# Transformer layer: top-256 attention, window pooling, gated feed-forward

A Trainium2 kernel in Tile, and a series of changes to it. Each change is traced through the code, then its result is given.

The kernel runs one layer over 1024 tokens of width 1024: index scores, a per-query search for the 256th largest score, attention and window pooling, an output projection, normalization and a gated feed-forward. The search is written as two generators, one counting on ScalarE and one on VectorE, whose steps `fill` and `need` place between other instructions by modelled queue clocks. The gate and up matmuls of the feed-forward use seven block products per 2x2 split; raw weight sets arrive by DMA in the two `SETS` buffers, and `make_block` splits them into high and low halves in the seven-slot `RING`. SBUF buffers are named word ranges of fixed areas, and many names cover the same words, so correctness rests on the order in which the code reads and writes them, from which the framework derives its semaphores. PSUM is shared by four one-bank `psA` tiles and two two-bank `psB` tiles.

## The inputs

The reference program's inputs, by name, type and shape:

~~~text
x: float32 [1, 1024, 1024]
c: float32 [1, 1024]
w_mod: float32 [1, 1024, 6144]
b_mod: float32 [1, 6144]
w_in: float32 [1, 1024, 2632]
w_pool: float32 [1, 4, 128, 128]
pool_scale: float32 [1, 512]
w_o: float32 [1, 1024, 1024]
ln1_g: float32 [1, 1024]
ln1_b: float32 [1, 1024]
w_gate: float32 [1, 1024, 2816]
w_up: float32 [1, 1024, 2816]
w_down: float32 [1, 2816, 1024]
ln2_g: float32 [1, 1024]
ln2_b: float32 [1, 1024]
~~~

## The kernel

This version passes the check below. Parts that the changes do not touch are left out, as marked.

~~~python
import math
from contextlib import ExitStack
import numpy as np
import concourse.bass as bass
import concourse.tile as tile
from concourse import mybir
from concourse.masks import make_identity
from concourse._compat import with_exitstack
F32 = mybir.dt.float32
F32R = mybir.dt.float32r
I32 = mybir.dt.int32
I16 = mybir.dt.int16
U16 = mybir.dt.uint16
BF16 = mybir.dt.bfloat16
AF = mybir.ActivationFunctionType
ALU = mybir.AluOpType
P = 128
S = 1024
D = 1024
NT = S // P
KT = D // P
NH = 8
HD = 64
TOPK = 256
FF = 2816
NFP = FF // P // 2
ALPHA = 2.0 ** 0.25
LN_EPS = 1e-5
WINDOWS = (2, 4, 8, 16)
BIG = 1.0e30
NEG = -3.0e38
NOT_TAKEN = -(2.0 ** 100)
SHARE_A = 0.5
SHARE_V = 0.7
TILES_A = [4, 3, 2]
TILES_V = [7, 6, 5]
PIN = "VAG"
W_POOL = (1, 3)
AHEAD = 2
Q_AT = ((1, 0), (2, 0))
WARM = 66
SLACK = {"V": 0.5, "A": 0.5}
SYNC = 0.1
UPDATE = "G"
POOL_AT = 3
LEAD = 6
REGION_G = (2, 6)
MULT_G = (0, 2, 3)
def f_(ap):
    return ap.bitcast(F32)
class Times:
    GRAIN = 64
    def __init__(self):
        self.sbuf = [np.zeros(4096), np.full(4096, " "), np.zeros(4096), np.full(4096, " ")]
        self.psum, self.prev = {}, {}
        self.dma = 0.0
        self.fill = None
    def place(self, ap):
        if ap.name in self.prev or ap.name in self.psum:
            p = self.psum.setdefault(ap.name, [np.zeros(2), np.full(2, " "), np.zeros(2), np.full(2, " ")])
            o = ap.offset % 1024
            return p, slice(o // 512, (o + ap.shape[-1] - 1) // 512 + 1) if len(ap.shape) == 2 else slice(0, 2)
        rng = getattr(ap.tensor, "manual_sbuf_range", None)
        if rng is None:
# ... lines 65 to 68 left out
        hi = lo
        for st, n in dims[1:]:
            if st < 0:
                lo += st * (n - 1)
            else:
                hi += st * (n - 1)
        g = self.GRAIN
        return self.sbuf, slice((rng[0] + es * lo) // g, (rng[0] + es * hi) // g + 1)
    def ready(self, q, outs, ins):
        t = 0.0
        for aps, kinds in ((outs, (0, 2)), (ins, (0,))):
            for ap in aps:
                if (p := self.place(ap)) is not None:
                    for k in kinds:
                        t = max(t, (p[0][k][p[1]] + SYNC * (p[0][k + 1][p[1]] != q)).max())
                    old = self.prev.get(ap.name)
                    if k == 2 and old in self.psum:
                        t = max(t, self.psum[old][2].max() + SYNC)
        return t
    def done(self, q, outs, ins, t):
        for aps, k in ((ins, 2), (outs, 0)):
            for ap in aps:
                if (p := self.place(ap)) is not None:
                    p[0][k][p[1]] = np.maximum(p[0][k][p[1]], t) if k else t
                    p[0][k + 1][p[1]] = q
class Queue:
    def __init__(self, tc, eng, name, pinned, times):
        self.tc, self.eng, self.name, self.pinned, self.times, self.t = tc, eng, name, pinned, times, 0.0
    def cost(self, op, out, k):
# ... lines 98 to 102 left out
        if self.name == "A":
            return max(0.19, 0.05 + n * 0.00088) + (0.09 if "accum_out" in k else 0)
        if self.name == "G":
            return 0.12 + n * (0.00225 if op == "tensor_tensor" else 0.00125)
        if out.dtype in (BF16, I16, U16) and op in ("tensor_scalar", "tensor_tensor", "tensor_copy"):
            return 0.07 + n * (0.00065 if "accum_out" in k or op == "tensor_tensor" else 0.0003)
        return 0.07 + n * (0.00053 if op == "tensor_scalar" else 0.00106)
    def __getattr__(self, op):
        f = getattr(self.eng, op)
        def call(*a, **k):
            tm = self.times
            aps = [x for x in list(a) + list(k.values()) if hasattr(x, "tensor")]
            outs = aps[:1] + ([k["accum_out"]] if "accum_out" in k else []) + ([a[-1]] if op == "tensor_tensor_reduce" else [])
            ins = aps[1:]
            if self.name == "S":
# ... lines 118 to 139 left out
):
    nc = tc.nc
    pinned, times = set(), Times()
    V, A, G, T, SP = (Queue(tc, e, n, pinned, times) for e, n in
# ... lines 144 to 149 left out
    nc.alloc_sbuf_tensor("arena", [P, (at - nc.sbuf_base) // 4], F32)
    ps2 = ctx.enter_context(tc.tile_pool(name="ps2", bufs=2, space=bass.MemoryType.PSUM))
    ps1 = ctx.enter_context(tc.tile_pool(name="ps1", bufs=4, space=bass.MemoryType.PSUM))
    def buf(where, off, n, name, dt=F32):
        return nc.alloc_sbuf_tensor_at(f"{name}_{where}{off}", [P, n], dt, offset=area[where] + 4 * off).ap()
    n_ps = [0]
    ps_ring = {"ps1": [], "ps2": []}
    def ps_tile(pool, tag, n, depth, nm):
        n_ps[0] += 1
        t = pool.tile([P, n], F32, tag=tag, name=f"{nm}_{n_ps[0]}")
        ring = ps_ring[tag]
        times.prev[t[:, 0:n].name] = ring[-depth] if len(ring) >= depth else None
        ring.append(t[:, 0:n].name)
        return t
    def psA(nm="pa"):
        return ps_tile(ps1, "ps1", 512, 4, nm)
    def psB(nm="pb"):
        return ps_tile(ps2, "ps2", 1024, 2, nm)
    def dump(name, ap, r=False):
        if dbg is not None and name in dbg:
            SP.dma_start(dbg[name], ap)
    hT = [buf("H", k * 2048, 2048, "hT", F32R) for k in range(KT)]
    WS = [buf("W", k * 2048, 2048, "ws", F32R) for k in range(4)]
    RAW = [buf("R", i * 1024, 1024, "raw") for i in range(3)]
    GR = buf("G", 0, 1024, "gr")
    XS = buf("X", 0, 4224, "score")
    C = buf("C", 0, 768, "const")
    att, atm = buf("C", 768, 256, "att"), buf("C", 1024, 256, "atm")
    co = [0]
    def const(n):
        a = C[:, co[0] : co[0] + n]
        co[0] += n
        assert co[0] <= 768
        return a
# ... lines 184 to 203 left out
    def raw_slot():
        n_raw[0] += 1
        return RAW[(n_raw[0] - 1) % 3]
    def split(dst, raw, n, lo_eng=None):
        A.activation(dst[:, 0:n], raw, AF.Copy)
        (lo_eng or V).tensor_tensor(dst[:, n : 2 * n], raw, f_(dst[:, 0:n]), ALU.subtract)
    def load_w(dst, src, lo_eng=None):
        raw = raw_slot()
        SP.dma_start(raw, src)
        split(dst, raw, 1024, lo_eng)
    def hh(k, lo, t0, n):
        b = 1024 if lo else 0
        return hT[k][:, b + t0 : b + t0 + n]
    def ww(k, lo, c0, n):
        b = (1024 if lo else 0) + (k % 2) * 512
        return WS[k // 2][:, b + c0 : b + c0 + n]
    SPLITS = ((0, 0), (0, 1), (1, 0))
    def mm_k(ps, lhs, rhs, ks):
        for k in ks:
            for m, (a, b) in enumerate(SPLITS):
                T.matmul(ps, lhs(k, a), rhs(k, b), start=(k == 0 and m == 0), stop=(k == KT - 1 and m == 2))
# ... lines 225 to 241 left out
    def wikk(k, lo):
        b = (576 if lo else 0) + k * 72
        return wik[:, b : b + 72]
    def dot(wm, col):
        V.tensor_tensor_reduce(wm, wm, srow, 1.0, 0.0, ALU.mult, ALU.add, col)
# ... lines 247 to 283 left out
    V.tensor_tensor(silc, silc, ccol, ALU.mult)
    def rope(eng, dst, tmp, src, cosv, sinv):
        sv = src.rearrange("p n (two d) -> p n two d", two=2)
        tv = tmp.rearrange("p n (two d) -> p n two d", two=2)
        s4 = sinv.rearrange("p n (two d) -> p n two d", two=2)
        eng.tensor_tensor(tv, sv[:, :, ::-1, :], s4, ALU.mult)
        eng.tensor_tensor(dst, src, cosv, ALU.mult)
        eng.tensor_tensor(dst, dst, tmp, ALU.add)
    def bc(ap, n):
        return ap.unsqueeze(1).to_broadcast([P, n, 64])
    v3 = lambda ap: ap.rearrange("p (n d) -> p n d", d=64)
    def rope_tok(eng, raw, tmp, t):
        rope(eng, v3(raw), v3(tmp), v3(raw), bc(csv[:, t, 0, :], 8), bc(csv[:, t, 1, :], 8))
# ... lines 297 to 304 left out
    def rope_pool(t, pp):
        raw = rbr[:, (n_rb[0] % 3) * 512 : (n_rb[0] % 3) * 512 + 512]
        n_rb[0] += 1
        A.activation(raw, pp, AF.Copy)
        rope_tok(G, raw, ptmp, t)
        return raw
    def proj_pieces(t, w0=0):
        pp = psA("pj")
        def piece(k0):
            return lambda: mm_k(pp, lambda k, a: hh(k, a, t * P, P), lambda k, b: ww(k, b, 0, 512), [k0, k0 + 1])
        return pp, [piece(k0) for k0 in range(0, KT, 2)]
    q_spill = []
    raws = {}
    def q_evac(t, pp):
        q_spill.append((t, rope_pool(t, pp)))
    def q_flush(keep):
        while len(q_spill) > keep:
            t, raw = q_spill.pop(0)
            SP.dma_start(q_d[t], raw)
    def iq_take(i):
        A.activation(iqraw[:, (i - 2) * 512 : (i - 1) * 512], psq[i], AF.Copy)
    def iq_raw(i):
        return iqraw[:, (i - 2) * 512 : (i - 1) * 512]
# ... lines 328 to 330 left out
    MRING = [buf("T", 0, 1024, "modraw"), buf("T", 1024, 1024, "modraw"), buf("X", 6528, 1024, "modraw"),
             buf("V", 7168, 1024, "modraw")]
    n_m = [0]
    def mring():
        n_m[0] += 1
        return MRING[n_m[0] % 4]
    def gate_acc(row, acc, ring, ahead):
        slots = []
        def load(k):
            if k < KT:
                wm = ring()
                SP.dma_start(wm, wmg_in[row, k])
                slots.append(wm)
        for k in range(ahead):
            load(k)
        for k in range(KT):
            load(k + ahead)
            if k == 0:
                V.tensor_scalar(acc, slots[k], silc[:, 0:1], None, ALU.mult)
            else:
                V.scalar_tensor_tensor(acc, slots[k], silc[:, k : k + 1], acc, ALU.mult, ALU.add)
            yield
# ... lines 353 to 355 left out
        def load(u):
            if u < 16:
                wm = mring()
                SP.dma_start(wm, wmc_in[u // 8, u % 8])
                slots.append(wm)
# ... lines 361 to 415 left out
    rrr = buf("K", 4096, 4096, "relu")
    def q_transpose(src):
        pt = psA("qT")
        for pr in range(4):
            T.transpose(pt[:, pr * P : (pr + 1) * P], src[:, pr * P : (pr + 1) * P], ident)
        return pt
# ... lines 422 to 431 left out
    def chunks(n):
        return [(c, min(512, n - c)) for c in range(0, n, 512)]
# ... lines 434 to 455 left out
    def iq_ops(i):
        return qa2[:, (i % 2) * 1024 : (i % 2) * 1024 + 1024], ql2[:, (i % 2) * 512 : (i % 2) * 512 + 512]
# ... lines 458 to 465 left out
    assert o == 4224
    def score(i):
        return XS[:, s_off[i] : s_off[i] + P * (i + 1)]
    n_rr = [0]
    qt = [1, None, []]
    def q_piece():
        if not qt[2]:
            if qt[0] >= NT:
                return
            qt[1], qt[2] = proj_pieces(qt[0])
        qt[2].pop(0)()
        if not qt[2]:
            qpend.append((qt[0], qt[1]))
            qt[0] += 1
    for i in range(2, NT):
        n = P * (i + 1)
        qa, ql = iq_ops(i)
        sc = score(i)
        for pr in range(4):
            pe, po = psB("lg"), psB("lg")
            scores_pair(pe, po, qa, ql, pr, ikE, ikO, n)
            q_piece()
            if pr == 1 and i + 1 < NT:
                nxt = q_transpose(iq_raw(i + 1))
            for e, pp in ((0, pe), (1, po)):
# ... lines 491 to 499 left out
            next(mod_steps, None)
            if pr == 1 and i + 1 < NT:
                q_operands(nxt, *iq_ops(i + 1))
            if pr == 2 and qpend:
                q_flush(1)
                q_evac(*qpend.pop(0))
        dg = sc[:, n - P : n]
        G.affine_select(dg, dg, pattern=[[-1, P]], compare_op=ALU.is_ge, fill=NEG, base=0, channel_multiplier=1)
        dump(f"score{i}", sc)
    kA = buf("X", 4224, 448, "keysA")
    colsA = buf("X", 4672, 128, "colsA")
    junk7 = buf("X", 4800, 512, "junk").bitcast(BF16)
    junks = {7: junk7, 6: buf("X", 6528, 448, "junk").bitcast(BF16), 5: buf("X", 6976, 384, "junk").bitcast(BF16)}
    def junkd(i):
        return junks.get(i, junk7)[:, 0 : P * (i + 1)]
    kD = buf("T", 0, 960, "keysD")
    k4 = buf("T", 960, 320, "keys4")
    k5 = buf("T", 1280, 384, "keys5")
    junkA = buf("T", 1664, 384, "junkA").bitcast(BF16)
    colsD = buf("X", 8576, 64, "colsD")
    keys = {2: kA[:, 0:192], 3: kA[:, 192:448], 4: k4, 5: k5, 6: kD[:, 0:448], 7: kD[:, 448:960]}
    keys = {i: kw.bitcast(I16) for i, kw in keys.items()}
    biased = set()
    def bisect(tiles, cols, on_act):
        nt = len(tiles)
        col = lambda q: cols[:, q * 4 : q * 4 + nt]
        cntc, kp, sg, cand, pr, M, ng, th, ib, thr = (col(q) for q in range(10))
        flip = ib.bitcast(I16)[:, 0:nt]
        kv = {i: keys[i] for i in tiles}
        one = lambda c, m: c[:, m : m + 1]
        w_ = lambda i: (i + 1) / 8
        for m, i in enumerate(tiles):
            yield "V", 1.13 * w_(i)
            V.tensor_scalar(junkd(i), score(i), 0.0, 0.0, ALU.is_ge, ALU.add, accum_out=one(cntc, m))
        yield "V", 0.6
        V.tensor_scalar(pr, cntc, float(TOPK), None, ALU.is_ge)
        V.tensor_scalar(sg, pr, 2.0, -1.0, ALU.mult, ALU.add)
        V.tensor_scalar(flip, pr, 32768.0, -32768.0, ALU.mult, ALU.add)
        for m, i in enumerate(tiles):
            n = P * (i + 1)
            V.tensor_scalar(one(kp, m), one(pr, m), -float(2 * TOPK - 1 - n), -float(n - TOPK + 1), ALU.mult, ALU.add)
        for m, i in enumerate(tiles):
            yield "V", 1.1 * w_(i)
            hv = score(i).bitcast(I16).rearrange("p (n two) -> p n two", two=2)
            V.tensor_tensor(kv[i], hv[:, :, 1], one(flip, m).to_broadcast([P, P * (i + 1)]), ALU.bitwise_xor)
            if on_act:
                V.tensor_scalar(one(thr, m), one(kp, m), -2.0, -float(P * (i + 1)), ALU.mult, ALU.add)
        sum_w = sum(w_(i) for i in tiles)
        def search_v(bits, base, low):
            V.memset(cand, float(1 << (bits - 1)))
            for b in range(bits - 1, -1, -1):
                yield "V", 0.35 + 0.72 * sum_w
                for m, i in enumerate(tiles):
                    dt = U16 if low else I16
                    V.tensor_scalar(junkd(i).bitcast(dt), kv[i].bitcast(dt), one(cand, m), one(base, m),
                                    ALU.is_ge, ALU.add, accum_out=one(cntc, m))
                V.tensor_scalar(pr, cntc, 0.0, float(1 << b), ALU.is_ge, ALU.mult)
                off = -float(1 << (b - 1)) if b > 0 else -1.0
                V.scalar_tensor_tensor(cand, pr, off, cand, ALU.add, ALU.add)
        def search_a(bits, low):
            V.memset(cand, 0.5 - float(1 << (bits - 1)))
            for b in range(bits - 1, -1, -1):
                yield "A", 1.13 * sum_w + 0.18 * nt
                for m, i in enumerate(tiles):
                    A.activation(junkA[:, 0 : P * (i + 1)], kv[i].bitcast(U16 if low else I16), AF.Sign, bias=one(cand, m),
                                 accum_out=one(cntc, m))
                yield UPDATE, 0.5
                half = float(1 << (b - 1)) if b > 0 else 1.0
                if UPDATE == "V":
                    V.tensor_tensor(pr, cntc, thr, ALU.is_ge)
                    V.tensor_scalar(pr, pr, -float(1 << b), half, ALU.mult, ALU.add)
                    V.tensor_tensor(cand, cand, pr, ALU.add)
                else:
                    G.tensor_tensor(pr, cntc, thr, ALU.subtract)
                    G.tensor_scalar(pr, pr, 0.0, -float(1 << b), ALU.is_ge, ALU.mult)
                    G.tensor_scalar(pr, pr, half, 0.0, ALU.add, ALU.add)
                    G.tensor_tensor(cand, cand, pr, ALU.add)
            yield "V", 0.1
            V.tensor_scalar(cand, cand, -1.0, 0.5, ALU.mult, ALU.add)
        yield from (search_a(15, False) if on_act else search_v(15, kp, False))
        V.tensor_copy(M, cand)
        for m, i in enumerate(tiles):
            yield "V", 1.8 * w_(i)
            V.tensor_scalar(junkd(i).bitcast(I16), kv[i], one(M, m), one(kp, m), ALU.is_gt, ALU.add,
                            accum_out=one(ng, m))
            lv = score(i).bitcast(U16).rearrange("p (n two) -> p n two", two=2)
            V.scalar_tensor_tensor(kv[i].bitcast(U16), kv[i], one(M, m), lv[:, :, 0], ALU.is_equal, ALU.mult)
            if on_act:
                V.tensor_scalar(one(thr, m), one(ng, m), -2.0, -float(P * (i + 1)), ALU.mult, ALU.add)
        yield from (search_a(16, True) if on_act else search_v(16, ng, True))
        V.tensor_copy(ib.bitcast(I32), M)
        V.tensor_scalar(ib.bitcast(I32), ib.bitcast(I32), 16, None, ALU.logical_shift_left)
        V.tensor_copy(th.bitcast(I32), cand)
        V.tensor_tensor(th.bitcast(I32), th.bitcast(I32), ib.bitcast(I32), ALU.bitwise_or)
        V.tensor_tensor(M, th, sg, ALU.mult)
        for m, i in enumerate(tiles):
            n = P * (i + 1)
            sc = score(i)
            T1 = one(M, m)
            eq, lt = kv[i].bitcast(BF16), junkd(i)
            yield "V", 1.7 * w_(i) + 0.1
            V.tensor_scalar(eq, sc, T1, None, ALU.is_equal)
            V.tensor_scalar(lt, sc, T1, float(TOPK - n), ALU.is_lt, ALU.add, accum_out=one(ng, m))
            V.tensor_scalar(one(ng, m), one(ng, m), -0.5, None, ALU.add)
            yield "V", 1.6 * w_(i)
            left = sc.bitcast(BF16)[:, 0:n]
            V.tensor_tensor_scan(left[:, ::-1], eq[:, ::-1], eq[:, ::-1], one(ng, m), ALU.add, ALU.bypass)
            V.tensor_scalar(left, left, 0.0, None, ALU.is_lt)
            yield "V", 1.8 * w_(i)
            V.tensor_tensor(eq, eq, left, ALU.mult)
            V.tensor_tensor(lt, lt, eq, ALU.max)
            V.tensor_scalar(sc, lt, NOT_TAKEN, None, ALU.mult)
            dump(f"bias{i}", sc)
            biased.add(i)
    pinned.update(PIN)
    queues = {"V": V, "A": A, "G": G}
    streams = [[T.t, None, bisect(TILES_A, colsA, True)], [T.t, None, bisect(TILES_V, colsD, False)]]
    for st in streams:
        st[1] = next(st[2])
    def start(st):
        return max(st[0], queues[st[1][0]].t)
    def advance(st):
        fill, times.fill = times.fill, None
        q = queues[st[1][0]]
        try:
            st[1] = next(st[2])
        except StopIteration:
            streams.remove(st)
        st[0] = q.t
        times.fill = fill
    def need(i):
        while i not in biased:
            advance(min(streams, key=start))
    def fill(q, until):
        while True:
            todo = [st for st in streams if (st[1][0] == q.name and start(st) + st[1][1] <= until + SLACK.get(q.name, 0.0))
                    or (st[1][0] == "G" and start(st) < until)]
            if not todo:
                return
            advance(min(todo, key=start))
# ... lines 640 to 643 left out
    PADW = 1040
    ub = [buf("V", i * PADW, PADW, "ub") for i in range(3)] + [buf("V", 7152, PADW, "ub")]
    phi, plo = buf("V", 3120, 1024, "phi", F32R), buf("V", 4144, 1024, "plo", F32R)
    KR = buf("K", 0, 8192, "kr", F32R)
    VR = [buf("V", q * 4096, 4096, "vr", F32R) for q in range(2)]
    kst = KR.rearrange("p (h s) -> p h s", s=S)
    vst = [v.rearrange("p (t h two d) -> p t h two d", h=NH, two=2, d=HD) for v in VR]
    def u_mm(g, c):
        pp = psA("u")
        mm_k(pp, lambda k, b: ww(k, b, g * P, P), lambda k, a: hh(k, a, c * 512, 512), range(KT))
        return pp
    u_cur = {}
    def u_take(g, c, pp):
        own = ub[(3, 2, 3, 0)[g]]
        A.activation(own[:, 16 + c * 512 : 16 + (c + 1) * 512], pp, AF.Copy)
        if c == 0:
            return
# ... lines 661 to 668 left out
    def u_split(g):
        cur, own = u_cur[g]
        V.scalar_tensor_tensor(cur[:, 16:PADW], cur[:, 16:PADW], 1.0 / WINDOWS[g], own[:, 16:PADW], ALU.mult, ALU.subtract)
        A.activation(phi, cur[:, 16:PADW], AF.Copy)
    def u_split2(g):
        cur, own = u_cur[g]
        V.tensor_tensor(plo, cur[:, 16:PADW], f_(phi), ALU.subtract)
# ... lines 676 to 697 left out
    def v_take(t, pp):
        vt = vst[t // 4][:, t % 4]
        A.activation(vt[:, :, 0, :], v3(pp), AF.Copy)
        V.tensor_tensor(vt[:, :, 1, :], v3(pp), f_(vt[:, :, 0, :]), ALU.subtract)
    def gate_fin(dst, acc, row, base):
        SP.dma_start(base, bg_in[row : row + 1, :].to_broadcast([P, 1024]))
        for c in range(2):
            pm = psA("gt")
            cc = slice(c * 512, (c + 1) * 512)
            T.matmul(pm, ones, acc[:, cc], start=True, stop=True)
            V.tensor_tensor(dst[:, cc], base[:, cc], pm, ALU.add)
    def w_loads(w_in):
        for kp in range(3):
            raws[kp] = raw_slot()
            SP.dma_start(raws[kp], w_in[kp])
        raws[3] = w_in
    def w_split(kp):
        split(WS[kp], raws[kp], 1024, G if kp in W_POOL else V)
        if kp == 0:
            raws[3], w_in = raw_slot(), raws[3]
            SP.dma_start(raws[3], w_in[3])
    late = {}
    def at_(slot, f):
        late.setdefault(slot, []).append(f)
# ... lines 722 to 735 left out
    def u_f(g, c):
        return lambda pp, ks: mm_k(pp, lambda k, b: ww(k, b, g * P, P), lambda k, a: hh(k, a, c * 512, 512), ks)
    def t_f(t):
        return lambda pp, ks: mm_k(pp, lambda k, a: hh(k, a, t * P, P), lambda k, b: ww(k, b, 0, 512), ks)
    def take(t, pp, slot):
        raw = rope_pool(t, pp)
        at_(slot, lambda: k_transpose(t, raw))
    groups = [("u", g, c) for g in (3, 2, 1, 0) for c in range(2)] + [("k", t, 0) for t in range(NT)] + [("v", t, 0) for t in range(NT)]
    PAIRS = (0, 6, 8, 14, 16)
# ... lines 745 to 783 left out
    def stat_cols(n):
        o = n_st[0]
        n_st[0] = (o + n) % 128 if o + n + n <= 128 else 0
        return stat[0][:, o : o + n]
# ... lines 788 to 794 left out
    def q_load(i):
        raw = raw_slot()[:, 0:512]
        SP.dma_start(raw, q_d[i])
        return raw
    def q_make(i, raw, pt=None):
        b = qab[i]
        qops[i] = (b[:, 0:1024], b[:, 1024:1536])
        q_operands(pt if pt is not None else q_transpose(raw), *qops[i])
# ... lines 803 to 811 left out
    def cat_slot(g):
        return WS[g]
# ... lines 814 to 816 left out
    def u_scores(u):
        g, pr, i = u
        n = P * (i + 1)
        qa, ql = qops[i]
        pse, pso = psB("s"), psB("s")
        scores_pair(pse, pso, qa, ql, pr, kst[:, 2 * pr, :], kst[:, 2 * pr + 1, :], n)
        live[u] = [pse, pso]
# ... lines 824 to 840 left out
    def u_norm(u):
        o_, sums = live[u]
        V.reciprocal(sums, sums)
        for sm, su in o_:
            G.tensor_scalar(sm, sm, su, 0.0, ALU.mult, ALU.add)
# ... lines 846 to 860 left out
    def pair_pv(g, pr):
        po = psA("o")
        J = 2 * g + 1
# ... lines 864 to 875 left out
    def pair_cat(g, pr, po):
        A.activation(atm[0:64, :], po[64:128, 0:256], AF.Copy)
        A.activation(atm[64:128, :], po[0:64, 256:512], AF.Copy)
        V.tensor_tensor(att[0:64, :], po[0:64, 0:256], atm[0:64, :], ALU.add)
        V.tensor_tensor(att[64:128, :], po[64:128, 256:512], atm[64:128, :], ALU.add)
        ca = cat_slot(g)
        G.tensor_scalar(ca[:, pr * 256 : (pr + 1) * 256], att, 1.0, 0.0, ALU.mult, ALU.add)
        G.tensor_tensor(ca[:, 1024 + pr * 256 : 1024 + (pr + 1) * 256], att, f_(ca[:, pr * 256 : (pr + 1) * 256]), ALU.subtract)
    HR = buf("H", 0, 28672, "hr", F32R)
    WO = [VR[1][:, 0:2048], VR[1][:, 2048:4096]] + [HR[:, 16384 + q * 2048 : 16384 + (q + 1) * 2048] for q in range(6)]
    wo_raw = {}
    def wo_load(k):
        wo_raw[k] = raw_slot()
        SP.dma_start(wo_raw[k], wo_in[k])
        G.tensor_tensor(wo_raw[k], wo_raw[k], GR, ALU.mult)
    def wo_split(k):
        split(WO[k], wo_raw[k], 1024)
    PLT = HR[:, 10240:16384].rearrange("p (g a q t) -> p g a q t", a=2, q=4, t=256)
    PLT0 = buf("T", 0, 2048, "plT", F32R).rearrange("p (a q t) -> p a q t", a=2, q=4)
    pl_raw = {}
    def pool_load(q):
        pl_raw[q] = raw_slot()
        SP.dma_start(pl_raw[q], pool_d[q])
    def pool_split(q):
        r = pl_raw[q].rearrange("p (g t) -> p g t", t=256)
        for hi, lo, src in ((PLT0[:, 0, q], PLT0[:, 1, q], r[:, 0]),
                            (PLT[:, ::-1, 0, q], PLT[:, ::-1, 1, q], r[:, 1:4])):
            A.activation(hi, src, AF.Copy)
            V.tensor_tensor(lo, src, f_(hi), ALU.subtract)
    nu = len(units)
    for u in units[0:AHEAD]:
        u_scores(u)
# ... lines 908 to 910 left out
    for n_, u in enumerate(units):
# ... lines 912 to 914 left out
        if n_ + AHEAD < nu:
            u_scores(units[n_ + AHEAD])
            u_exp(units[n_ + AHEAD])
        if i % 2 == 1 and n_ > 0:
            g_, pr_, _ = units[n_ - 1]
            pair_cat(g_, pr_, pair_pv(g_, pr_))
        if AHEAD == 2 and n_ + 1 < nu:
            u_norm(units[n_ + 1])
        u_trans(u)
        if g > 0 and (pr, i % 2) in Q_AT:
            t = 2 * (g - 1) + 1 - Q_AT.index((pr, i % 2))
            q_make(t, q_load(t))
        if g == 0 and n_ == nu - 7:
            wo_load(0)
        if g == 0 and n_ == nu - 5:
            wo_split(0)
            wo_load(1)
# ... lines 932 to 945 left out
    XR = [buf("X", t * 1024, 1024, "res") for t in range(NT)]
    ORDER = [7, 6, 5, 4, 3, 2, 1, 0]
    for t in ORDER:
        SP.dma_start(XR[t], x_in[t * P : (t + 1) * P, :])
    def cat_op(k, lo, t):
        g, q0 = t // 2, (t % 2) * P
        if k < 4:
            b = lo * 1024 + k * 256 + q0
            return cat_slot(g)[:, b : b + P]
        return (PLT[:, 3 - g] if g else PLT0)[:, lo, k - 4, q0 : q0 + P]
    stat[0] = buf("C", 1152, 128, "stat")
    def layer_norm_tile(z):
        c = stat_cols(24)
        st, mv, v = c[:, 0:12], c[:, 12:14], c[:, 14:15]
        y, a, nm = c[:, 15:16], c[:, 16:17], c[:, 17:18]
        for hf in range(2):
            V.bn_stats(st[:, hf * 6 : (hf + 1) * 6], z[:, hf * 512 : (hf + 1) * 512])
        V.bn_aggr(mv, st)
        V.tensor_scalar(v, mv[:, 1:2], LN_EPS, None, ALU.add)
        V.tensor_scalar(y.bitcast(I32), v.bitcast(I32), 1, None, ALU.logical_shift_right)
        V.tensor_scalar(y.bitcast(I32), y.bitcast(I32), -1.0, 1597463007.0, ALU.mult, ALU.add)
        for _ in range(3):
            V.scalar_tensor_tensor(a, y, v, y, ALU.mult, ALU.mult)
            V.tensor_scalar(a, a, -0.5, 1.5, ALU.mult, ALU.add)
            V.tensor_tensor(y, y, a, ALU.mult)
        V.scalar_tensor_tensor(nm, mv[:, 0:1], -1.0, y, ALU.mult, ALU.mult)
        A.activation(z, z, AF.Identity, bias=nm, scale=y)
    def wo_mm(pp, t, k, c):
        for m, (a, b) in enumerate(SPLITS):
            T.matmul(pp, cat_op(k, a, t), WO[k][:, b * 1024 + c * 512 : b * 1024 + (c + 1) * 512],
                     start=(k == 0 and m == 0), stop=(k == KT - 1 and m == 2))
    def wo_evac(t, c, pp):
        z = XR[t][:, c * 512 : (c + 1) * 512]
        V.scalar_tensor_tensor(z, z, float(np.float32(ALPHA)), pp, ALU.mult, ALU.add)
    B11, T3, T2, B21, T1, T4, B22 = range(7)
    TOK = HR.rearrange("p (i b w) -> p i b w", b=7, w=1024)
    STAGE = [buf("W", g * 2048, 2048, "stage") for g in range(4)]
    def staged(i, b):
        s_, q = (0 if b in (B11, B21, B22, 7) else 1), {B11: 0, B21: 1, B22: 2, 7: 3, T1: 0, T2: 1, T3: 2, T4: 3}[b]
        return STAGE[(1 if i == 3 else 3) - s_][:, q * 512 : (q + 1) * 512]
    def region_t(t):
        z, i = XR[t], (7 - t) // 2
        for c in range(2):
            q = staged(i, (B11, B21, 7, B22)[2 * (t % 2) + c])
            pt = psA("xT")
            for k in range(4):
                T.transpose(pt[:, k * P : (k + 1) * P], z[:, (4 * c + k) * P : (4 * c + k + 1) * P], ident)
            for k in range(4):
                kk = 4 * c + k
                s_, b_ = h2c[:, kk : kk + 1], h2c[:, 8 + kk : 9 + kk]
                dst = q[:, k * P : (k + 1) * P]
                if c == 0:
                    V.tensor_scalar(dst, pt[:, k * P : (k + 1) * P], s_, b_, ALU.mult, ALU.add)
                else:
                    A.activation(dst, pt[:, k * P : (k + 1) * P], AF.Identity, bias=b_, scale=s_)
    def region_sums(i):
        f = lambda b: staged(i, b)
        q12 = f(7)
        V.tensor_tensor(f(T1), q12, f(B11), ALU.subtract)
        G.tensor_tensor(f(T3), f(B22), q12, ALU.subtract)
        V.tensor_tensor(f(T2), f(B22), f(T1), ALU.subtract)
        V.tensor_tensor(f(T4), f(B21), f(T2), ALU.subtract)
    def region_split(i):
        f = lambda b: staged(i, b)
        for b in (B11, T3, T2, B21, T1, T4, B22):
            A.activation(TOK[:, i, b, 0:512], f(b), AF.Copy)
            (G if b in REGION_G else V).tensor_tensor(TOK[:, i, b, 512:1024], f(b), f_(TOK[:, i, b, 0:512]), ALU.subtract)
    RING = [buf("R", 2048, 1024, "wblk", F32R), buf("V", 6144, 1024, "wblk", F32R), buf("V", 7168, 1024, "wblk", F32R)]
    RING += [buf("T", q * 1024, 1024, "wblk", F32R) for q in range(2)] + [buf("W", 6144 + q * 1024, 1024, "wblk", F32R) for q in range(2)]
    NRING = len(RING)
    SETS = [buf("R", 0, 2048, "wraw"), buf("W", 0, 2048, "wraw")]
    ACTS = [buf("W", (4096, 5120, 2048, 3072)[q], 1024, "act", F32R) for q in range(4)]
    GTMP = [buf("V", 4096 + q * 512, 512, "gtmp") for q in range(4)]
    UTMP = [buf("X", 8192 + q * 512, 512, "utmp") for q in range(3)]
    STEPS = (("A11", B11), ("S3", T3), ("S2", T2), ("A12", B21), ("S1", T1), ("A22", T4), ("S4", B22))
    loads, blocks = [], []
    for p in range(NFP):
        for kind in ("g", "d", "u"):
            if kind == "d" and not 1 <= p < NFP - 1:
                continue
            n_set = len(loads)
            loads.append((kind, p - 1 if kind == "d" else p))
            what = [(fi, c) for c in (0, 1) for fi in (0, 1)] if kind == "d" else [s_[0] for s_ in STEPS]
            blocks += [(n_set, w_, w_ == what[-1]) for w_ in what]
    for p in (NFP - 2, NFP - 1):
        blocks += [(len(loads), (fi, c), fi * c == 1) for c in (0, 1) for fi in (0, 1)]
        loads.append(("d", p))
    pos = {"made": 0, "used": 0}
    def block(n):
        return RING[n % NRING] if n + 1 < len(blocks) else last_block
    last_block = TOK[:, 0, 4]
    def load_set(n):
        if n < len(loads):
            kind, p = loads[n]
            SP.dma_start(SETS[n % 2], {"g": wg_in, "u": wup_in, "d": wd_in}[kind][p])
    def make_block():
        if pos["made"] == len(blocks):
            return
        n_set, w_, end = blocks[pos["made"]]
        dst = block(pos["made"])
        pos["made"] += 1
        r = SETS[n_set % 2]
        if loads[n_set][0] == "d":
            fi, c = w_
            src = r[:, fi * 1024 + c * 512 : fi * 1024 + (c + 1) * 512]
            G.tensor_tensor(src, src, GR[:, c * 512 : (c + 1) * 512], ALU.mult)
        else:
            a11, a12, a21, a22 = (r[:, q * 512 : (q + 1) * 512] for q in range(4))
            src = {"A11": a11, "S3": a11, "S2": a11, "A12": a12, "S1": a21, "A22": a22, "S4": a12}[w_]
            if w_ == "S3":
                G.tensor_tensor(a11, a11, a21, ALU.subtract)
            elif w_ == "S2":
                G.tensor_tensor(a11, a22, a11, ALU.subtract)
            elif w_ == "S1":
                G.tensor_tensor(a21, a21, a22, ALU.add)
            elif w_ == "S4":
                G.tensor_tensor(a12, a12, a11, ALU.subtract)
        split(dst, src, 512)
        if end:
            load_set(n_set + 2)
    def use_blocks(n):
        pos["used"] += n
        while pos["made"] < min(pos["used"] + LEAD, len(blocks)):
            make_block()
    def act_split(dst, s, j):
        A.activation(dst[:, j], s[:, j], AF.Copy)
        G.tensor_tensor(dst[:, 512 + j.start : 512 + j.stop], s[:, j], f_(dst[:, j]), ALU.subtract)
    def gu_step(kind, n, i0, ni, act):
        b = STEPS[n][1]
        w_ = RING[(pos["used"] + n) % NRING] if i0 + ni < 4 else RING[pos["used"] % NRING]
        j = slice(i0 * P, (i0 + ni) * P)
        ps_ = psA("gu")[:, 0 : ni * P]
        pv = ps_.rearrange("p (i q) -> p i q", q=P)
        for k in range(4):
            for m, (x, y) in enumerate(SPLITS):
                T.matmul(pv, w_[:, x * 512 + k * P : x * 512 + (k + 1) * P], TOK[:, i0 : i0 + ni, b, y * 512 + k * P : y * 512 + (k + 1) * P],
                         start=(k == 0 and m == 0), stop=(k == 3 and m == 2))
        ta, tb, tc_, td = (x[:, j] for x in (GTMP if kind == "g" else UTMP + UTMP[0:1]))
        def out(q, val):
            if kind == "g":
                A.activation(val, val, AF.Silu)
            else:
                s_ = GTMP[(0, 2, 1, 3)[q]]
                (G if q in MULT_G else V).tensor_tensor(s_[:, j], s_[:, j], val, ALU.mult)
                act_split(act[q], s_, j)
        add = lambda dst, x: V.tensor_tensor(dst, x, ps_, ALU.add)
        if n == 0:
            A.activation(ta, ps_, AF.Copy)
        elif n == 1:
            add(tb, ta)
        elif n == 2:
            add(tc_, ta)
            add(tb, tb)
        elif n == 3:
            add(ta, ta)
            out(0, ta)
        elif n == 4:
            add(td, tb)
            add(tc_, tc_)
            out(3, td)
        elif n == 5:
            add(tb, tb)
            out(2, tb)
        else:
            add(tc_, tc_)
            out(1, tc_)
    def gate_up(kind, act, after=None):
        for n in range(7):
            gu_step(kind, n, 0, 4, act)
            use_blocks(1)
            if after is not None:
                after(n)
    def act_op(q, lo, t):
        o = lo * 512 + (7 - t) // 2 * P
        return q[t % 2][:, o : o + P]
    n_g = [0]
    def g2_ring():
        n_g[0] += 1
        return RAW[n_g[0] % 2]
    first = {}
    pw = psB("wo")
    first[(7, 0)], first[(7, 1)] = pw[:, 0:512], pw[:, 512:1024]
    pw = psB("wo")
    first[(6, 0)], first[(6, 1)] = pw[:, 0:512], pw[:, 512:1024]
    first[(5, 0)], first[(5, 1)] = psA("wo"), psA("wo")
    for k in range(KT):
        for t in (7, 6, 5):
            for c in range(2):
                wo_mm(first[(t, c)], t, k, c)
    for t in (7, 6, 5):
        for c in range(2):
            wo_evac(t, c, first[(t, c)])
        layer_norm_tile(XR[t])
        dump(f"xn{t}", XR[t])
    g2 = gate_acc(1, GR, g2_ring, 1)
    mid = {(4, 1): lambda: region_t(7), (3, 0): lambda: (region_t(6), region_sums(0), region_split(0)), (3, 1): lambda: region_t(5),
           (2, 0): lambda: (region_t(4), region_sums(1), region_split(1)), (1, 0): lambda: region_t(3), (1, 1): lambda: (region_t(2), region_sums(2))}
    for t in (4, 3, 2, 1, 0):
        pw = psB("wo")
        ps_ = pw[:, 0:512], pw[:, 512:1024]
        for c in range(2):
            for k in range(KT):
                wo_mm(ps_[c], t, k, c)
            if (t, c) in mid:
                mid[(t, c)]()
        for c in range(2):
            wo_evac(t, c, ps_[c])
        layer_norm_tile(XR[t])
        dump(f"xn{t}", XR[t])
        for _ in range(3):
            next(g2, None)
        if t == 2:
            load_set(0)
        if t == 1:
            make_block()
    for _ in g2:
        pass
    for _ in range(4):
        make_block()
    region_split(2)
    lnb = buf("W", 4096, 2048, "lnb")
    SP.dma_start(lnb, ln_in[0:1, :].to_broadcast([P, 2048]))
    for _ in range(2):
        make_block()
    for n in range(7):
        gu_step("g", n, 0, 2, None)
        if n == 1:
            region_t(1)
        if n == 5:
            region_t(0)
            region_sums(3)
            region_split(3)
    load_set(1)
    brow = buf("W", 2048, 1024, "brow")
    todo = list(ORDER)
    def affine(n=0):
        if todo:
            t = todo.pop(0)
            V.tensor_tensor(XR[t], XR[t], lnb[:, 0:1024], ALU.mult)
            (G if t % 2 else V).tensor_tensor(XR[t], XR[t], lnb[:, 1024:2048], ALU.add)
    for n in range(7):
        gu_step("g", n, 2, 2, None)
        use_blocks(1)
        affine()
    gate_fin(GR, GR, 1, brow)
    gate_up("u", ACTS, lambda n: affine() if n < 4 else None)
    def down(p):
        for c in range(2):
            wds = [RING[(pos["used"] + fi) % NRING] for fi in (0, 1)]
            for t in ORDER:
                pp = psA("dn")
                for fi in (0, 1):
                    for m, (a, b) in enumerate(SPLITS):
                        T.matmul(pp, act_op(ACTS[2 * fi : 2 * fi + 2], a, t), wds[fi][:, b * 512 : (b + 1) * 512],
                                 start=(fi == 0 and m == 0), stop=(fi == 1 and m == 2))
                z = XR[t][:, c * 512 : (c + 1) * 512]
                if p == 0:
                    V.scalar_tensor_tensor(z, z, float(np.float32(ALPHA)), pp, ALU.mult, ALU.add)
                else:
                    V.tensor_tensor(z, z, pp, ALU.add)
            use_blocks(2)
# ... lines 1207 to 1212 left out
    gate_up("u", acts[4:8])
    while pos["made"] < len(blocks):
        make_block()
    lnb2 = [buf("H", 21504 + q * 1024, 1024, "lnb2") for q in (0, 1)]
    for q in (0, 1):
        SP.dma_start(lnb2[q], ln_in[1:2, q * 1024 : (q + 1) * 1024].to_broadcast([P, 1024]))
    for t in ORDER:
        for c in range(2):
            pp = psA("dn")
            for q in range(4):
                for m, (a, b) in enumerate(SPLITS):
                    T.matmul(pp, act_op(acts[2 * q : 2 * q + 2], a, t), block(pos["used"] + 4 * (q // 2) + 2 * c + q % 2)[:, b * 512 : (b + 1) * 512],
                             start=(q == 0 and m == 0), stop=(q == 3 and m == 2))
            z = XR[t][:, c * 512 : (c + 1) * 512]
            V.tensor_tensor(z, z, pp, ALU.add)
# ... lines 1228 to 1232 left out
def host_layout(inputs):
# ... lines 1234 to 1239 left out
    win = a["w_in"][0]
    pos = np.arange(S, dtype=np.float32)
    ex = (-np.arange(0, HD, 2, dtype=np.float32) / np.float32(HD)).astype(np.float64)
    inv = (10000.0 ** ex).astype(np.float32)
    ang = (pos[:, None] * inv[None, :]).astype(np.float64)
    cos, sin = np.cos(ang).astype(np.float32), np.sin(ang).astype(np.float32)
    cs = np.concatenate([cos, cos, -sin, sin], axis=1)
    cnt = np.ones((4, 16), np.float32)
    for g, w in enumerate(WINDOWS):
        for t in range(16):
            cnt[g, t] = np.float32(w) / np.float32(min(t + 1, w))
    gu = lambda w: f(w.reshape(8, P, NFP, 2, P).transpose(2, 1, 3, 0, 4).reshape(NFP, P, 2048))
    pair = lambda w: f(w.reshape(4, 2, P, 512).transpose(0, 2, 1, 3).reshape(4, P, 1024))
    return {
        "x": f(x),
# ... lines 1255 to 1279 left out
_INS = ["x", "xT", "c", "cs", "cnt", "crow", "wma", "wmc", "wmg", "bcol", "bg", "wiq", "wikw", "wu", "wq", "wk", "wv",
        "wpool", "pscale", "wo", "lncol", "ln", "wg", "wup", "wd"]
def kernel(**inputs):
# ... lines 1283 to 1289 left out
    for name in _INS:
        a = host[name]
        arrays[f"in_{name}_dram"] = a
        args.append(nc.dram_tensor(f"in_{name}_dram", a.shape, _mybir.dt.from_np(a.dtype), kind="ExternalInput").ap())
    args.append(nc.dram_tensor("out_0_dram", (S, D), _mybir.dt.float32, kind="ExternalOutput").ap())
# ... lines 1295 to 1299 left out
~~~

## The check

Each version is built for the chip and then run in the instruction-level simulator with its race detector on. The run must end, and the outputs must be finite and agree with the reference within bounds. A version can fail by a data race (a PSUM bank conflict among them), a semaphore race, a deadlock, NaN or inf, wrong values, a read of memory that it has not written, or a refusal by the build. The simulator fills memory that was never written with NaN and refuses most reads of bytes that still belong to an earlier tile. Tile gives a tile its slot at its first write; tiles of one tag take their slots in the order in which the code first writes them, while other ready work may be reordered; a deadlock over slots is found when the kernel is built.

## Change 1, to the kernel above

~~~diff
--- before.py
+++ after.py
@@ -44,8 +44,10 @@
 UPDATE = "G"
 POOL_AT = 3
 LEAD = 6
-REGION_G = (2, 6)
+REGION_G = (1, 2, 4, 6)
 MULT_G = (0, 2, 3)
+EARLY_G = 0
+MID = ((3, 0), (3, 0.5), (3, 1), (2, 0), (2, 0.5), (2, 1), (1, 0), (0, 0))
 def f_(ap):
     return ap.bitcast(F32)
 class Times:
@@ -1034,17 +1036,19 @@
     def block(n):
         return RING[n % NRING] if n + 1 < len(blocks) else last_block
     last_block = TOK[:, 0, 4]
+    def raw_set(n):
+        return SETS[(n + 1) % 2 if n else 0]
     def load_set(n):
         if n < len(loads):
             kind, p = loads[n]
-            SP.dma_start(SETS[n % 2], {"g": wg_in, "u": wup_in, "d": wd_in}[kind][p])
+            SP.dma_start(raw_set(n), {"g": wg_in, "u": wup_in, "d": wd_in}[kind][p])
     def make_block():
         if pos["made"] == len(blocks):
             return
         n_set, w_, end = blocks[pos["made"]]
         dst = block(pos["made"])
         pos["made"] += 1
-        r = SETS[n_set % 2]
+        r = raw_set(n_set)
         if loads[n_set][0] == "d":
             fi, c = w_
             src = r[:, fi * 1024 + c * 512 : fi * 1024 + (c + 1) * 512]
@@ -1060,8 +1064,8 @@
                 G.tensor_tensor(a21, a21, a22, ALU.add)
             elif w_ == "S4":
                 G.tensor_tensor(a12, a12, a11, ALU.subtract)
-        split(dst, src, 512)
-        if end:
+        split(dst, src, 512, G if pos["made"] <= EARLY_G else V)
+        if end and n_set:
             load_set(n_set + 2)
     def use_blocks(n):
         pos["used"] += n
@@ -1132,22 +1136,28 @@
         for t in (7, 6, 5):
             for c in range(2):
                 wo_mm(first[(t, c)], t, k, c)
-    for t in (7, 6, 5):
+    for t in (5, 7, 6):
         for c in range(2):
             wo_evac(t, c, first[(t, c)])
+    for t in (7, 6, 5):
         layer_norm_tile(XR[t])
         dump(f"xn{t}", XR[t])
     g2 = gate_acc(1, GR, g2_ring, 1)
-    mid = {(4, 1): lambda: region_t(7), (3, 0): lambda: (region_t(6), region_sums(0), region_split(0)), (3, 1): lambda: region_t(5),
-           (2, 0): lambda: (region_t(4), region_sums(1), region_split(1)), (1, 0): lambda: region_t(3), (1, 1): lambda: (region_t(2), region_sums(2))}
+    mid = [lambda: region_t(7), lambda: region_t(6), lambda: (region_sums(0), region_split(0)), lambda: region_t(5), lambda: region_t(4),
+           lambda: (region_sums(1), region_split(1)), lambda: region_t(3), lambda: (region_t(2), region_sums(2))]
+    mid = dict(zip(MID, mid))
     for t in (4, 3, 2, 1, 0):
-        pw = psB("wo")
-        ps_ = pw[:, 0:512], pw[:, 512:1024]
+        if t == 4:
+            ps_ = psA("wo"), psA("wo")
+        else:
+            pw = psB("wo")
+            ps_ = pw[:, 0:512], pw[:, 512:1024]
         for c in range(2):
             for k in range(KT):
                 wo_mm(ps_[c], t, k, c)
-            if (t, c) in mid:
-                mid[(t, c)]()
+            for at in ((t, c), (t, c + 0.5)):
+                if at in mid:
+                    mid[at]()
         for c in range(2):
             wo_evac(t, c, ps_[c])
         layer_norm_tile(XR[t])
@@ -1167,16 +1177,23 @@
     SP.dma_start(lnb, ln_in[0:1, :].to_broadcast([P, 2048]))
     for _ in range(2):
         make_block()
+    load_set(1)
     for n in range(7):
         gu_step("g", n, 0, 2, None)
         if n == 1:
             region_t(1)
+        if n == 4:
+            for c in range(2):
+                pm = psA("gt")
+                T.matmul(pm, ones, GR[:, c * 512 : (c + 1) * 512], start=True, stop=True)
+                A.activation(GR[:, c * 512 : (c + 1) * 512], pm, AF.Copy)
         if n == 5:
             region_t(0)
             region_sums(3)
             region_split(3)
-    load_set(1)
+    load_set(2)
     brow = buf("W", 2048, 1024, "brow")
+    SP.dma_start(brow, bg_in[1:2, :].to_broadcast([P, 1024]))
     todo = list(ORDER)
     def affine(n=0):
         if todo:
@@ -1187,7 +1204,7 @@
         gu_step("g", n, 2, 2, None)
         use_blocks(1)
         affine()
-    gate_fin(GR, GR, 1, brow)
+    G.tensor_tensor(GR, GR, brow, ALU.add)
     gate_up("u", ACTS, lambda n: affine() if n < 4 else None)
     def down(p):
         for c in range(2):
~~~

The change remaps raw weight sets through `raw_set`, reschedules the region steps through `MID`, moves token tile 4 to `psA` tiles, and splits the `GR` gate sum from its bias add. Two things are to be checked: whether every `load_set` fills its `SETS` buffer after the previous occupant's last use and before its own `make_block`, and whether each region step finds `XR` normalized and its `STAGE` buffers no longer needed as `cat_slot`.

`raw_set` puts sets 0 and 1 in `SETS[0]`, set 2 in `SETS[1]`, and alternates from there, so set n + 2 shares set n's buffer for n of 1 or more. Set 0's seven blocks come from 1 + 4 + 2 calls. `load_set(1)` follows the seventh, and block 7 is made when `used` reaches 2. `load_set(2)` follows `region_split(3)`, which reads `STAGE[0]` on the same words, and block 14 waits for `used` 9. Later loads follow their buffer's `end` block. `load_set(0)` at t = 2 follows the eighth and last step of `g2`, whose `RAW` slots share its words. So every load falls between old reads and new.

`MID` runs `region_t` of 7 and 6 at t = 3, 5 and 4 at t = 2, 3 at t = 1, 2 at t = 0; each `XR` was normalized earlier. Regions 0 to 2 write `STAGE[3]` and `STAGE[2]`, the cat slots of token tiles 7 to 4, whose `wo_mm` calls end at t = 4. Region 3 takes the other two after the loop. Tiles 5 and 4 fill four `psA` slots, evacuated before `region_t(7)`. `GR` passes through `ones` once and gains `brow` before block 21 uses it.

Verdict: it passes the check.

Result: the version passed the check.

## Change 2, on top of change 1

~~~diff
--- before.py
+++ after.py
@@ -518,6 +518,7 @@
     k4 = buf("T", 960, 320, "keys4")
     k5 = buf("T", 1280, 384, "keys5")
     junkA = buf("T", 1664, 384, "junkA").bitcast(BF16)
+    junkB = buf("X", 7360, 192, "junkB").bitcast(BF16)
     colsD = buf("X", 8576, 64, "colsD")
     keys = {2: kA[:, 0:192], 3: kA[:, 192:448], 4: k4, 5: k5, 6: kD[:, 0:448], 7: kD[:, 448:960]}
     keys = {i: kw.bitcast(I16) for i, kw in keys.items()}
@@ -528,11 +529,14 @@
         cntc, kp, sg, cand, pr, M, ng, th, ib, thr = (col(q) for q in range(10))
         flip = ib.bitcast(I16)[:, 0:nt]
         kv = {i: keys[i] for i in tiles}
+        ja = junkA if 4 in tiles or 3 in tiles and len(TILES_A) == 1 else junkB
+        def trash(i):
+            return (ja if on_act else junkd(i))[:, 0 : P * (i + 1)]
         one = lambda c, m: c[:, m : m + 1]
         w_ = lambda i: (i + 1) / 8
         for m, i in enumerate(tiles):
             yield "V", 1.13 * w_(i)
-            V.tensor_scalar(junkd(i), score(i), 0.0, 0.0, ALU.is_ge, ALU.add, accum_out=one(cntc, m))
+            V.tensor_scalar(trash(i), score(i), 0.0, 0.0, ALU.is_ge, ALU.add, accum_out=one(cntc, m))
         yield "V", 0.6
         V.tensor_scalar(pr, cntc, float(TOPK), None, ALU.is_ge)
         V.tensor_scalar(sg, pr, 2.0, -1.0, ALU.mult, ALU.add)
@@ -958,18 +962,18 @@
     stat[0] = buf("C", 1152, 128, "stat")
     def layer_norm_tile(z):
         c = stat_cols(24)
-        st, mv, v = c[:, 0:12], c[:, 12:14], c[:, 14:15]
+        st, mv, v, w = c[:, 0:12], c[:, 12:14], c[:, 14:15], c[:, 18:19]
         y, a, nm = c[:, 15:16], c[:, 16:17], c[:, 17:18]
         for hf in range(2):
             V.bn_stats(st[:, hf * 6 : (hf + 1) * 6], z[:, hf * 512 : (hf + 1) * 512])
         V.bn_aggr(mv, st)
         V.tensor_scalar(v, mv[:, 1:2], LN_EPS, None, ALU.add)
         V.tensor_scalar(y.bitcast(I32), v.bitcast(I32), 1, None, ALU.logical_shift_right)
+        V.tensor_scalar(w, v, -0.5, None, ALU.mult)
         V.tensor_scalar(y.bitcast(I32), y.bitcast(I32), -1.0, 1597463007.0, ALU.mult, ALU.add)
         for _ in range(3):
-            V.scalar_tensor_tensor(a, y, v, y, ALU.mult, ALU.mult)
-            V.tensor_scalar(a, a, -0.5, 1.5, ALU.mult, ALU.add)
-            V.tensor_tensor(y, y, a, ALU.mult)
+            V.scalar_tensor_tensor(a, y, w, y, ALU.mult, ALU.mult)
+            V.scalar_tensor_tensor(y, a, 1.5, y, ALU.add, ALU.mult)
         V.scalar_tensor_tensor(nm, mv[:, 0:1], -1.0, y, ALU.mult, ALU.mult)
         A.activation(z, z, AF.Identity, bias=nm, scale=y)
     def wo_mm(pp, t, k, c):
~~~

The change sends the first count's throwaway output of the `on_act` stream to `junkA` or `junkB`, and folds the Newton step of `layer_norm_tile` into two instructions using a new column `w`. Two things are to be checked: whether `trash(i)` fits its buffer and overwrites nothing still needed there, and whether the new steps compute the same `y` with `w` inside its own statistics columns.

With `TILES_A = [4, 3, 2]`, `4 in tiles` selects `junkA` for the `on_act` stream: 384 words of T from word 1664, or 768 bf16 elements. `trash(i)` takes 640, 512 and 384 of them. `k5` ends at word 1664, so the keys in T lie below. `junkA` is a discard output: the count and the later `AF.Sign` activations deliver their results through `accum_out`. `MRING` names these words too, but `next(mod_steps, None)` steps it in the score loop, ahead of the streams. The other stream takes `junkd(i)`, so `junkB` is chosen for no write. The output fits and destroys nothing live, and `junk7` receives three writes fewer.

`stat_cols(24)` hands out 24 columns per call. Columns 0 to 17 were taken; `w` is column 18, written from `v` before the loop. `(y * w) * y` is -0.5·v·y², and `(a + 1.5) * y` is the former update. Scaling by -0.5 is exact in fp32, so the roundings of `y` agree too.

Verdict: it passes the check.

Result: the version passed the check.

## Change 3, to the kernel above

~~~diff
--- before.py
+++ after.py
@@ -1175,8 +1175,9 @@
             region_t(0)
             region_sums(3)
             region_split(3)
-    load_set(1)
+    load_set(2)
     brow = buf("W", 2048, 1024, "brow")
+    SP.dma_start(brow, bg_in[1:2, :].to_broadcast([P, 1024]))
     todo = list(ORDER)
     def affine(n=0):
         if todo:
@@ -1187,7 +1188,7 @@
         gu_step("g", n, 2, 2, None)
         use_blocks(1)
         affine()
-    gate_fin(GR, GR, 1, brow)
+    G.tensor_tensor(GR, GR, brow, ALU.add)
     gate_up("u", ACTS, lambda n: affine() if n < 4 else None)
     def down(p):
         for c in range(2):
~~~

The change replaces the explicit `load_set(1)` with `load_set(2)`, starts the `brow` load earlier, and replaces `gate_fin` on `GR` with one addition of `brow`. Two things are to be checked: whether `SETS[1]` holds the data of set 1 when `make_block` builds that set's blocks, and whether `GR` already holds its sum across partitions when `brow` is added.

`load_set(n)` fills `SETS[n % 2]`. The seventh block of set 0 ends with `load_set(n_set + 2)`, which already puts set 2 into `SETS[0]`. The explicit `load_set(2)` after `region_split(3)` fetches the same set into the same buffer again. `load_set(n_set + 2)` names sets 2 and up, so set 1 has no load and `SETS[1]`, W words 0 to 2047, is unfilled.

In the second gate loop `use_blocks(1)` brings `used` to 1, for which the seven made blocks suffice, then to 2, which needs eight. Block 7 is `A11` of set 1: in `split`, ScalarE copies `SETS[1][:, 0:512]`. Those bytes still belong to `STAGE[0]`, where `region_sums(3)` wrote `T1`. The simulator refuses the read; a chip would take region sums for weights.

`GR` has a second fault. `gate_acc` leaves one partial sum per partition, and the matmul with `ones` is gone, so `brow` is added to partials. That addition stands after the loop and first matters at block 21, so the unfilled set is met first.

Verdict: it reads memory that it has not written, or goes out of bounds.

Result: the version read memory that it had not written, or went out of bounds.

~~~text
RuntimeError: Attempt to read data for sbuf tensor wraw_W0_4272 (id: 111) accessed memory that's potentially conflicting with
  - stage_W0_4260 (line 154, id: 99)
~~~

## Change 4, on top of change 2

~~~diff
--- before.py
+++ after.py
@@ -518,7 +518,6 @@
     k4 = buf("T", 960, 320, "keys4")
     k5 = buf("T", 1280, 384, "keys5")
     junkA = buf("T", 1664, 384, "junkA").bitcast(BF16)
-    junkB = buf("X", 7360, 192, "junkB").bitcast(BF16)
     colsD = buf("X", 8576, 64, "colsD")
     keys = {2: kA[:, 0:192], 3: kA[:, 192:448], 4: k4, 5: k5, 6: kD[:, 0:448], 7: kD[:, 448:960]}
     keys = {i: kw.bitcast(I16) for i, kw in keys.items()}
@@ -529,14 +528,11 @@
         cntc, kp, sg, cand, pr, M, ng, th, ib, thr = (col(q) for q in range(10))
         flip = ib.bitcast(I16)[:, 0:nt]
         kv = {i: keys[i] for i in tiles}
-        ja = junkA if 4 in tiles or 3 in tiles and len(TILES_A) == 1 else junkB
-        def trash(i):
-            return (ja if on_act else junkd(i))[:, 0 : P * (i + 1)]
         one = lambda c, m: c[:, m : m + 1]
         w_ = lambda i: (i + 1) / 8
         for m, i in enumerate(tiles):
             yield "V", 1.13 * w_(i)
-            V.tensor_scalar(trash(i), score(i), 0.0, 0.0, ALU.is_ge, ALU.add, accum_out=one(cntc, m))
+            V.tensor_scalar(junkd(i), score(i), 0.0, 0.0, ALU.is_ge, ALU.add, accum_out=one(cntc, m))
         yield "V", 0.6
         V.tensor_scalar(pr, cntc, float(TOPK), None, ALU.is_ge)
         V.tensor_scalar(sg, pr, 2.0, -1.0, ALU.mult, ALU.add)
@@ -1195,9 +1191,8 @@
             region_t(0)
             region_sums(3)
             region_split(3)
-    load_set(2)
+    load_set(1)
     brow = buf("W", 2048, 1024, "brow")
-    SP.dma_start(brow, bg_in[1:2, :].to_broadcast([P, 1024]))
     todo = list(ORDER)
     def affine(n=0):
         if todo:
@@ -1208,7 +1203,7 @@
         gu_step("g", n, 2, 2, None)
         use_blocks(1)
         affine()
-    G.tensor_tensor(GR, GR, brow, ALU.add)
+    gate_fin(GR, GR, 1, brow)
     gate_up("u", ACTS, lambda n: affine() if n < 4 else None)
     def down(p):
         for c in range(2):
~~~

The change removes `junkB` and `trash`, returns the first count to `junkd(i)`, replaces `load_set(2)` with `load_set(1)`, and restores `gate_fin` in place of the `brow` load and addition. Two things are to be checked: whether `SETS[1]` holds the data of set 2 when `make_block` builds that set's blocks, and whether `GR` is summed across partitions through `ones` exactly once.

`raw_set` gives sets 0 and 1 `SETS[0]` and set 2 `SETS[1]`. `load_set(1)` already stands after set 0's seventh block; the second `load_set(1)`, after `region_split(3)`, rewrites `SETS[0]` with the same data. Set 0's `end` loads nothing because of `if end and n_set`, and set 1's `end` calls `load_set(3)`, again `SETS[0]`. Set 2 is never fetched.

The second gate loop leaves `used` at 7 and 13 blocks made. In `gate_up("u", ACTS, ...)`, `used` 8 makes block 13, the last of set 1, and `used` 9 makes block 14, `A11` of set 2. ScalarE then copies `SETS[1][:, 0:512]`, W words 0 to 511, which still belong to `STAGE[0]`, where `region_sums(3)` wrote `T1`. The simulator refuses the read; a chip would use region sums as weights.

`GR` is wrong as well: the step at `n == 4` already summed it through `ones`, and `gate_fin` sums the 128 equal rows again. That runs earlier but yields only wrong finite numbers, visible when outputs are compared, so the read stops the run first.

Verdict: it reads memory that it has not written, or goes out of bounds.

Result: the version read memory that it had not written, or went out of bounds.

~~~text
RuntimeError: Attempt to read data for sbuf tensor wraw_W0_4272 (id: 111) accessed memory that's potentially conflicting with
  - stage_W0_4260 (line 156, id: 99)
~~~
